# A change to a kernel

A Trainium2 kernel in raw Bass. Each change is traced through the code before it is run; then its result is given, and at the end why.

## The inputs

From the reference program:

~~~python
D_MODEL = 1024
BATCH = 1
SEQ = 512
DEPTH = 2
HEAD_DIM = 64
SWA_HEADS = 6
SWA_WIDTH = SWA_HEADS * HEAD_DIM
DILATED_BRANCHES = ((128, 1), (512, 4), (2048, 16))
SWA_BLOCK = 128
S5_CHANNELS = 256
S5_GROUP = 16
S5_GROUPS = S5_CHANNELS // S5_GROUP
S5_STATE = 64
S5_DT_MIN = 1e-3
S5_DT_MAX = 1e-1
MLA_HEADS = 6
MLA_NOPE = 64
MLA_ROPE = 32
MLA_QK = MLA_NOPE + MLA_ROPE
MLA_V = 64
MLA_WIDTH = MLA_HEADS * MLA_V
MLA_Q_LORA = 256
MLA_KV_LORA = 128
ROPE_THETA = 10000.0
ATTN_BLOCK = 128
D_MIX = SWA_WIDTH + S5_CHANNELS + MLA_WIDTH
IN_SPLITS = (SWA_WIDTH, SWA_WIDTH, SWA_WIDTH, S5_CHANNELS, MLA_Q_LORA, MLA_KV_LORA, MLA_ROPE)
IN_COLS = 3 * SWA_WIDTH + S5_CHANNELS + MLA_Q_LORA + MLA_KV_LORA + MLA_ROPE
T5_BUCKETS = 32
T5_MAX_DISTANCE = 2048
PEER_KEYS = 128
PEER_EXPERTS = PEER_KEYS * PEER_KEYS
PEER_HEADS = 8
PEER_TOPK = 16
PEER_DKEY = 256
PEER_BLOCK = 128
EPS = 1e-6
kernel_name = "hybrid_swa_s5_mla_peer_trunk"
~~~

The reference program's inputs, by name, type and shape:

~~~text
x: float32 [1, 512, 1024]
c: float32 [1, 1024]
w_in: float32 [2, 1024, 1824]
w_out: float32 [2, 1024, 1024]
mix_gain: float32 [2, 1024]
norm1_gain: float32 [2, 1024]
norm2_gain: float32 [2, 1024]
w_ada: float32 [2, 1024, 6144]
b_ada: float32 [2, 6144]
rel_bias: float32 [6, 32]
swa_q_gain: float32 [2, 64]
swa_k_gain: float32 [2, 64]
mla_q_lora_gain: float32 [2, 256]
mla_kv_lora_gain: float32 [2, 128]
w_uq: float32 [2, 256, 576]
w_ukv: float32 [2, 128, 768]
mla_q_gain: float32 [2, 96]
mla_k_gain: float32 [2, 96]
s5_a_re: float32 [2, 16, 64]
s5_a_im: float32 [2, 16, 64]
s5_b_re: float32 [2, 16, 64, 16]
s5_b_im: float32 [2, 16, 64, 16]
s5_c_re: float32 [2, 16, 16, 64]
s5_c_im: float32 [2, 16, 16, 64]
s5_d: float32 [2, 256]
s5_log_dt: float32 [2, 16]
w_glu: float32 [2, 256, 256]
b_glu: float32 [2, 256]
peer_wq: float32 [2, 1024, 2048]
peer_subkeys: float32 [2, 8, 2, 128, 128]
peer_u: float32 [2, 16384, 1024]
peer_v: float32 [2, 16384, 1024]
~~~

## The kernel

This version passes the check below. Parts that the changes do not touch are left out, as marked.

~~~python
import itertools
import math
from contextlib import ExitStack
import numpy as np
import concourse.bass as bass
from concourse import mybir
ALU = mybir.AluOpType
ACT = mybir.ActivationFunctionType
AX = mybir.AxisListType
F32 = mybir.dt.float32
I32 = mybir.dt.int32
U32 = mybir.dt.uint32
P = 128
D = 1024
KD = D // P
S = 512
T = S // P
DEPTH = 2
TILES = DEPTH * T
# ... lines 20 to 23 left out
GROUPS = 16
STATE = 64
GC = 16
SJ = GROUPS * STATE // P
# ... lines 28 to 35 left out
PH = 8
TOPK = 16
SLOTS = PH * TOPK
# ... lines 39 to 49 stand in the diff
EPS = 1e-6
BUCKETS = 32
# ... lines 52 to 65 left out
WIDE = 256
# ... lines 67 to 81 left out
    mult = sum(((dist >= 0) & (dist % dil == 0) & (dist <= window)).astype(np.float32)
               for window, dil in BRANCHES)
# ... lines 84 to 106 left out
class Link:
    def __init__(self, eng, own):
        self.eng, self.own, self.count = eng, own, {}
    def mark(self, ins, sem=None):
        sem = sem or self.own
        n = self.count[sem.name] = self.count.get(sem.name, 0) + 1
        ins.then_inc(sem, 1)
        return n
    def __call__(self, ins, sem=None):
        n = self.mark(ins, sem)
        self.eng.wait_ge(sem or self.own, n)
# ... lines 118 to 120 left out
        self.due = next(work, None)
# ... lines 122 to 125 left out
AHEAD = (4, 0, 1, 2, 3)
# ... lines 127 to 133 left out
def clocks():
    start, phase = [-LEAD], [0]
    for j in range(1, TILES + 1):
        start.append(max(phase[j - 1], start[j - 1] + PERIOD))
        phase.append(max(phase[j - 1] + PAIRS, start[j] + READY) if j < TILES else None)
    return start, phase
# ... lines 140 to 149 stand in the diff
def plain_pairs(m):
    return sum(m_ % PAIRS >= CROWDED for m_ in range(m + 1))
def at(j, step):
    return START[j] + step + (2 if step >= 4 else 0)
def early_lots(j):
    return lots_of(j)[:-1] if j + 1 < TILES else lots_of(j)
# ... lines 156 to 184 left out
def build(nc, a, out):
    outer = ExitStack()
    with outer:
        def sem(name):
            return outer.enter_context(nc.semaphore(name))
        top = FLOOR
        def place(name, shape, dt=F32, offset=None):
            nonlocal top
            size = -(-4 * math.prod(shape[1:]) // 32) * 32
            if offset is None:
                offset = top
                top += size
# ... lines 197 to 203 stand in the diff
        HT = place("HT", [P, KD, P])
        YT, SQ5, G5, YB = (place(s, [P, 2, P], offset=aside + 1024 * i) for i, s in enumerate(("YT", "SQ5", "G5", "YB")))
        KTS = place("KTS", [P, 3, S])
        KTM = place("KTM", [QK, HEADS, S])
        VS = place("VS", [P, T, SWA])
# ... lines 209 to 216 left out
        SKT = place("SKT", [P, 2, 2 * P])
# ... lines 218 to 228 left out
        MODC = place("MODC", [P, 2, 2, KD])
# ... lines 230 to 235 left out
        RN = place("RN", [P, 2])
        NMX = place("NMX", [P, 4])
# ... lines 238 to 244 stand in the diff
        ONE = place("ONE", [P, 8])
        base = top
        ZB = [place(f"ZB{i}", [P, 4, P], offset=base + 2048 * i) for i in range(7)]
        PB = place("PB", [P, 2, S], offset=base)
        PT = place("PT", [P, 2, S], offset=base + 4096)
        BM = place("BM", [P, 2, S], offset=base + 8192)
# ... lines 251 to 254 left out
        CT = place("CT", [P, 3, P], offset=base + 18432)
        QM = place("QM", [P, HEADS, QK], offset=base + 19968)
        KC = place("KC", [P, HEADS, QK], offset=base + 22272)
        UT = place("UT", [P, 2, P], offset=base + 24576)
        PRJ = place("PRJ", [P, 1184], offset=base + 25600)
# ... lines 260 to 268 stand in the diff
        SC = place("SC", [P, 2 * LATE, KEYS], offset=base)
        T1 = place("T1", [P, 2 * PH, TOPK], offset=base + 8192)
        I1 = place("I1", [P, 2 * PH, TOPK], U32, offset=base + 9216)
        I1f = place("I1f", [P, 2 * PH, TOPK], offset=base + 10240)
        B1 = place("B1", [P, PH, TOPK], offset=base + 11264)
        BC = place("BC", [P, PH, TOPK], U32, offset=base + 11776)
        EQ = place("EQ", [P, LOT, TOPK], offset=base + 12288)
        CA = place("CA", [P, STAIR], offset=base + 16384)
        B2 = place("B2", [P, 2, LOT], U32, offset=base + 17408)
# ... lines 278 to 294 stand in the diff
        wr = nc.alloc_sbuf_tensor_at("wr", [HEADS + 1, TOEP], F32, offset=FLOOR + 3136)
# ... lines 296 to 300 left out
        PS = outer.enter_context(nc.psum_tensor("PS", [P, 8, 512], F32))
        toep = nc.dram_tensor("toep", (HEADS + 1, TOEP), F32, kind="Internal").ap()
        skew = nc.dram_tensor("skew", (HEADS + 1, P, TOEP + 1), F32, kind="Internal").ap()
        xend = nc.dram_tensor("xend", (T, P, D), F32, kind="Internal").ap()
        ahead = nc.dram_tensor("ahead", (len(AHEAD), P, WIDE), F32, kind="Internal").ap()
        dve_step, act_step, route_step, gate_set = sem("dve_step"), sem("act_step"), sem("route_step"), sem("gate_set")
        consts, bias_in, lp_in, s5b_in, gb_in = (sem(s) for s in ("consts", "bias_in", "lp_in", "s5b_in", "gb_in"))
        rel_in, bias_rows, bias_copied, bias_stored, skew_in, exp_c, cbc_in = (
            sem(s) for s in ("rel_in", "bias_rows", "bias_copied", "bias_stored", "skew_in", "exp_c", "cbc_in"))
        w_in = [sem(f"w_in{b}") for b in range(2 + FIRST)]
        sk_in = [sem(f"sk_in{b}") for b in range(2)]
        bm_in = [sem(f"bm_in{b}") for b in range(2)]
        bm0_in = sem("bm0_in")
        ring_in = [sem(f"ring_in{b}") for b in range(RING)]
        w_done = sem("w_done")
        keep_in, keep_done = sem("keep_in"), sem("keep_done")
        ad_dot, ad_ev, ad_mm, ad_out, ad_gain, modc = (
            sem(s) for s in ("ad_dot", "ad_ev", "ad_mm", "ad_out", "ad_gain", "modc"))
        k_act, k_dve, bw_tp, bw_ev, tab_f, tab = (sem(f"s5_{s}") for s in ("k_act", "k_dve", "bw_tp", "bw_ev", "tab_f", "tab"))
# ... lines 320 to 325 stand in the diff
        n1_ss, n1_rs, n1_h, n1_tp, n1_ev = (sem(f"n1_{s}") for s in ("ss", "rs", "h", "tp", "ev"))
        u_ev, bu_mm, rotated, prod, y_mm, s5_y, s5_sq, s5_z, s5_th, s5_g, s5_gate, s5_yb = (
            sem(f"s5_{s}") for s in ("u_ev", "bu_mm", "rotated", "prod", "y_mm", "y", "sq", "z", "th", "g", "gate", "yb"))
        carried = sem("s5_carried")
        yb_tp, yb_ev, wi_ev = sem("yb_tp"), sem("yb_ev"), sem("wi_ev")
        sq_c, sq_q, at_rs, cn, cq_tp, ct_ev, swa_n, swa_tp, swa_ev, sq3, v_ev, prep_used, mla_n, mla_tp, mla_ev = (
            sem(f"at_{s}") for s in ("sq_c", "sq_q", "rs", "cn", "cq_tp", "ct_ev", "swa_n", "swa_tp", "swa_ev", "sq3",
                                     "v_ev", "prep_used", "mla_n", "mla_tp", "mla_ev"))
        lg, lmax, pexp, ptp, pev, omm, at_fin = (sem(f"at_{s}") for s in ("lg", "lmax", "pexp", "ptp", "pev", "omm", "fin"))
        mx_ss, mx_rs, mx_n, mx_tp, mx_ev, wo_res = (sem(f"mx_{s}") for s in ("ss", "rs", "n", "tp", "ev", "res"))
        n2_ss, n2_h, n2_tp, n2_ev = (sem(f"n2_{s}") for s in ("ss", "h", "tp", "ev"))
        q_mm, q_ev, s_ev, s_mm = sem("q_mm"), sem("q_ev"), sem("s_ev"), sem("s_mm")
        g_in, g_exp, idx_done = sem("g_in"), sem("g_exp"), sem("idx_done")
        dotted, squared, gated, diag_in, summed = (sem(f"v_{s}") for s in ("dotted", "squared", "gated", "diag_in", "summed"))
        sides_lo, sides_hi, folded, x_done = (sem(f"f_{s}") for s in ("sides_lo", "sides_hi", "folded", "x_done"))
# ... lines 341 to 348 left out
        slot, turn, before, held = [], [], [], {}
# ... lines 350 to 359 left out
        def ahead_sums(r):
            return (XM, H2)[r % 2][:, 1, :]
# ... lines 362 to 372 stand in the diff
            if c[2] // 4 < 2:
# ... lines 374 to 376 left out
        def ada_kept(eng, m):
            if ada_order[m][2] // 4 == 4:
                eng.wait_ge(ad_gain, gain_count[m])
            else:
                eng.wait_ge(ad_out, out_count[m])
        def sp_program(sp):
# ... lines 383 to 401 left out
            def keep(l):
                if l:
                    sp.wait_ge(keep_done, KEPT * T * l)
# ... lines 405 to 426 left out
            def load_s5(l):
                sp.dma_start(S5P[:, :, :].rearrange("p i j -> p (i j)"), a["p_s5a"][l]).then_inc(s5b_in, 16)
                sp.dma_start(STP[:, :], a["c_steps"]).then_inc(s5b_in, 16)
                sp.dma_start(BRI[:, :, :, :].rearrange("p c j g -> p (c j g)"), a["p_s5b"][l]).then_inc(s5b_in, 16)
                sp.dma_start(CW[:, :, :, :].rearrange("p c j g -> p (c j g)"), a["p_s5c"][l]).then_inc(s5b_in, 16)
            def store_f(k):
                sp.wait_ge(x_done, k + 1)
                dst = xend[k] if k < T else out[0, (k - T) * P:(k - T + 1) * P, :]
                sp.dma_start(dst, HM[:, :]).then_inc(xf_out, 16)
            def load_x(j):
# ... lines 437 to 440 left out
                else:
                    sp.wait_ge(xf_out, 16 * (j - T + 1))
                    src = xend[j - T]
                sp.dma_start(XM[:, j % 2, :], src).then_inc(xm_in, 16)
# ... lines 445 to 458 left out
            load_s5(0)
# ... lines 460 to 466 stand in the diff
            chunk(order[7])
            chunks_ahead(3)
            for q in range(4):
                sp.dma_start(NG[32 * q:32 * q + 32, :],
                             a["norm2_gain"][1, q * WIDE:(q + 1) * WIDE].partition_broadcast(32)).then_inc(ng_in, 16)
# ... lines 472 to 477 left out
            sp.dma_start(bass.AP(skew.tensor, 0, [[TOEP + 1, P], [P * (TOEP + 1), HEADS + 1], [1, TOEP]]),
                         bass.AP(toep.tensor, 0, [[0, P], [TOEP, HEADS + 1], [1, TOEP]])).then_inc(skew_in, 16)
            for j in range(TILES):
                l, t = divmod(j, T)
                mine = order[16:18] if j == 0 else order[number[("wi", j, 0)]:number[("glu", j, 0)] + 1]
                late = order[number[("glu", j, 0)] + 1:number[("wq", j, 0)]]
                for c in mine:
                    if c == ("wi", T, 2):
                        sp.wait_ge(mx_ev, 8 * j)
                        sp.dma_start(LP[:, :], a["p_lp"][l]).then_inc(lp_in, 16)
# ... lines 488 to 494 stand in the diff
                    if c == ("wi", j, 1):
                        load_x(j)
                        if j == T:
# ... lines 498 to 500 left out
                    if c == ("uk", 1, 0):
# ... lines 502 to 508 stand in the diff
                for c in late[:early]:
# ... lines 510 to 580 left out
        def pe_program(pe):
# ... lines 582 to 602 left out
            def ada_dot(c):
# ... lines 604 to 606 left out
                row = 24 * c[1] + c[2]
# ... lines 608 to 627 left out
            def reduce_ahead(r):
# ... lines 629 to 634 left out
                row = 24 + 4 * AHEAD[r]
                for q in range(4):
                    last = pe.matmul(PS[32 * q:32 * q + 32, r % 4, 0:WIDE], ONE[:, 0:1].to_broadcast([P, 32]),
                                     ahead_sums(r)[:, q * WIDE:(q + 1) * WIDE], start=True, stop=(AHEAD[r] < 2), skip_group_check=True)
                if AHEAD[r] >= 2:
                    for q in range(4):
                        last = pe.matmul(PS[32 * q:32 * q + 32, r % 4, 0:WIDE],
# ... lines 642 to 647 stand in the diff
                    for c in range(2):
                        last = pe.transpose(PS[:, 6 + h, c * P:(c + 1) * P],
                                            BBS[:, c, 4 * h:4 * h + 4, :].rearrange("p j g -> p (j g)"), eye)
                    last.then_inc(bw_tp, 1)
            def tile(j):
# ... lines 653 to 656 left out
                pe.wait_ge(q_ev, PH * j) if j else pe.wait_ge(ad_out, 8)
# ... lines 658 to 676 left out
                pe.wait_ge(bw_ev, 2 * (l + 1))
# ... lines 678 to 833 left out
                for k in range(KD):
                    last = pe.transpose(PS[:, 4 + k // 4, k % 4 * P:(k % 4 + 1) * P], HM[:, k * P:(k + 1) * P], eye)
                    if k % 4 == 3:
                        last.then_inc(mx_tp, 1)
                for i in range(4):
                    yield at(j, 35 + i)
                    if i < KEPT:
                        pe.wait_ge(keep_in, 16 * KEPT * (l + 1))
# ... lines 842 to 846 left out
                    if i == 0:
# ... lines 848 to 865 stand in the diff
                                        H2[:, j % 2, k * P:(k + 1) * P], eye)
                    if k % 4 == 3:
                        last.then_inc(n2_tp, 1)
                def score(i):
                    m = PH * j + i
# ... lines 871 to 878 stand in the diff
                    last.then_inc(s_mm, 1)
                for i in range(PH):
                    yield at(j, 42 + 1.5 * i)
                    m, n = PH * j + i, number[("wq", j, i)]
# ... lines 883 to 892 left out
                    if j == 0 and i == 5:
# ... lines 894 to 899 stand in the diff
                pe.wait_ge(rel_in, 48)
# ... lines 901 to 907 left out
            def pair(k, i):
                m = PAIRS * k + i
                n = 2 * m
                if m == 0:
                    pe.wait_ge(ahead_ev, len(AHEAD) - 1)
                    pe.wait_ge(ahead_gain, 1)
                pe.wait_ge(diag_in, n + 2)
                for c in range(2):
                    if k > 0 and i == 0:
                        pe.wait_ge((sides_lo, sides_hi)[c], k)
                    for q in range(2):
                        row = ring[(n + q) % RING]
                        for r in range(2):
                            half = (r + q) % 2 * HALF
                            mm = pe.matmul(PS[half:half + HALF, 2 * c + r, :],
                                           DIAG[r * HALF:(r + 1) * HALF, (n + q) % DIAGS, :],
                                           row[r * HALF:(r + 1) * HALF, D + c * 512:D + (c + 1) * 512],
                                           start=(i == 0), stop=(i == PAIRS - 1), skip_group_check=True)
                        if c == 1:
# ... lines 927 to 932 stand in the diff
                        last = pe.matmul(PS[r * HALF:(r + 1) * HALF, 6 + c, :], fold[:, :], SIDES[:, c, r, :],
# ... lines 934 to 945 left out
        def act_program(act):
            link = Link(act, act_step)
            def first_columns():
                for i in range(9):
                    if i < 8:
# ... lines 951 to 953 left out
                        act.activation(ADP[:, :], PS[:, 4 + 2 * (i % 2), 0:WIDE], ACT.Copy).then_inc(ad_ev, 1)
                    if i >= 1:
                        act.wait_ge(ad_mm, i)
                        r, at_ = divmod(i - 1, 4)
                        act.activation(MODC[:, 0, r, 2 * at_:2 * at_ + 2], PS[:, 5 + 2 * ((i - 1) % 2), 0:4:2],
                                       ACT.Copy).then_inc(ad_out, 1)
                    yield
            def ada_take(c):
# ... lines 962 to 964 left out
                act.activation(ADP[:, :], PS[:, 6, WIDE:2 * WIDE], ACT.Copy).then_inc(ad_ev, 1)
            def ada_keep(c, bank):
                m, l, r, at_ = ada_number[c], c[1], c[2] // 4, c[2] % 4
                if r == 4:
                    return
                act.wait_ge(ad_mm, m + 1)
# ... lines 971 to 979 stand in the diff
                act.activation(dt, S5P[:, 2, :], ACT.Exp).then_inc(k_act, 1)
                yield "rates"
                act.wait_ge(k_dve, 3 * l + 1)
                act.activation(MAG[:, l, :], tmp, ACT.Exp).then_inc(k_act, 1)
                act.wait_ge(k_dve, 3 * l + 2)
                act.activation(sn, w, ACT.Sin, scale=TWO_PI).then_inc(k_act, 1)
                act.activation(s2, w, ACT.Sin, scale=TWO_PI / 2).then_inc(k_act, 1)
                yield "turns"
                act.wait_ge(tab_f, l + 1)
                link(act.activation(CS[:, :, :], SN[:, :, :], ACT.Sin, scale=TWO_PI / 2))
                yield "half"
                act.activation(SN[:, :, :], SN[:, :, :], ACT.Sin, scale=TWO_PI).then_inc(tab, 1)
                yield "sine"
                link(act.activation(CS[:, :, :], CS[:, :, :], ACT.Square, scale=math.sqrt(2.0)))
                yield "square"
                act.activation(CS[:, :, :], CS[:, :, :], ACT.Copy, scale=-1.0, bias=1.0).then_inc(tab, 1)
            def keep_ahead(r):
                if r == 0:
                    act.wait_ge(ahead_gain, 1)
                else:
# ... lines 1000 to 1002 left out
                    act.activation(STG[:, r % 2, :], PS[:, r % 4, 0:WIDE], ACT.Copy).then_inc(ahead_ev, 1)
                    act.wait_ge(ahead_ev, r)
                act.dma_start(ahead[r], STG[:, r % 2, :]).then_inc(ahead_out[r % 2], 16)
            def gates(j, g):
                act.wait_ge(g_in, lots_before(j) + g + 1)
                h0, h1 = lots_of(j)[g]
                gate = GATE[:, j % 2, TOPK * h0:TOPK * h1]
                act.activation(gate, gate, ACT.Exp).then_inc(g_exp, 1)
            def bw_evac(l):
                for h in range(2):
                    act.wait_ge(bw_tp, 2 * l + h + 1)
                    act.activation(BW[:, :, h, :], PS[:, 6 + h, 0:2 * P], ACT.Copy).then_inc(bw_ev, 1)
# ... lines 1015 to 1040 left out
            def tile(j):
# ... lines 1042 to 1061 left out
                for i in range(1, 8):
# ... lines 1063 to 1065 left out
                    if i == 1:
                        dst = PRJ[:, 768:1024]
                    elif i == 2:
                        dst = PRJ[:, 1024:1184]
                    elif i < 6:
                        dst = PRJ[:, (i - 3) * WIDE:(i - 2) * WIDE]
                    else:
                        dst = VS[:, t, (i - 6) * 192:(i - 5) * 192]
# ... lines 1074 to 1134 left out
                def evac(i):
# ... lines 1136 to 1138 left out
                        act.wait_ge(omm, m - 1)
                    act.activation(PT[:, i % 2, 0:width], PS[:, 6, 0:width], ACT.Copy).then_inc(pev, 1)
# ... lines 1141 to 1147 stand in the diff
                        act.activation(PB[:, i % 2, 0:width], PB[:, i % 2, 0:width], ACT.Exp, scale=-1.0,
                                       bias=NMX[:, i % 4:i % 4 + 1], accum_out=DEN[:, i:i + 1]).then_inc(pexp, 1)
# ... lines 1150 to 1164 left out
                for c, lo, hi in ((0, 0, SWA), (1, SWA, SWA + S5C), (2, SWA + S5C, D)):
                    act.wait_ge(at_fin, 2 * j + (1, 1, 2)[c])
                    act.activation(SQ[:, lo:hi], HM[:, lo:hi], ACT.Square, accum_out=V0[:, c:c + 1]).then_inc(mx_ss, 1)
                yield at(j, 33)
                act.wait_ge(mx_rs, j + 1)
                for c, lo, hi in ((0, 0, SWA), (1, SWA, SWA + S5C), (2, SWA + S5C, D)):
                    act.activation(HM[:, lo:hi], HM[:, lo:hi], ACT.Copy, scale=RS[:, c:c + 1]).then_inc(mx_n, 1)
                yield at(j, 34)
                for k in range(KD):
                    if k % 4 == 0:
# ... lines 1175 to 1188 stand in the diff
                                   ACT.Copy).then_inc(n2_ev, 1)
                def score_ev(i):
                    act.wait_ge(s_mm, PH * j + i + 1)
                    dst = SC[:, 2 * i:2 * i + 2, :].rearrange("p h n -> p (h n)") if i < LATE else SKT[:, i % 2, :]
                    act.activation(dst, PS[:, 6 + i % 2, 0:WIDE], ACT.Copy).then_inc(s_ev, 1)
                due = [(b, g) for g, b in enumerate(gate_clock(j)[:-1])]
                for i in range(PH + 1):
# ... lines 1196 to 1201 left out
                    if i < PH:
                        act.wait_ge(w_done, number[("wq", j, i)] + 1)
                        if i >= 2:
                            act.wait_ge(s_mm, PH * j + i - 1)
                        act.activation(QP[:, i % 2, :], PS[:, 4 + i % 2, 0:WIDE], ACT.Copy).then_inc(q_ev, 1)
                    if i >= 1:
                        score_ev(i - 1)
                    if j == 0 and i == 6:
# ... lines 1210 to 1218 stand in the diff
                act.activation(ccol[:, 1, :], ccol[:, 0, :], ACT.Exp, scale=-1.0).then_inc(exp_c, 1)
                first8 = first_columns()
                next(first8)
                head(0, 0)
                next(tables0)
# ... lines 1224 to 1283 left out
        def dve_program(dve):
# ... lines 1285 to 1297 left out
            def once():
# ... lines 1299 to 1303 left out
                dve.tensor_copy(CBC[:, :, :], ccol[:, 0, :].unsqueeze(2).to_broadcast([P, KD, 32])).then_inc(cbc_in, 1)
# ... lines 1305 to 1312 left out
            def column_scale(l):
                if l == 0:
                    dve.wait_ge(ad_out, ada_done(0, 1))
                else:
                    dve.wait_ge(modc_in, 16 * 2 * KD)
                link(dve.tensor_tensor(MODC[:, l, :, :], MODC[:, l, :, :], G1C[:, l, 0:2, :], ALU.add))
                dve.scalar_tensor_tensor(MODC[:, l, 1, :], MODC[:, l, 1, :], 1.0, G1C[:, l, 2, :],
# ... lines 1320 to 1329 stand in the diff
                link(dve.tensor_scalar(LQ[:, 0:1], LP[:, LP_SQ:LP_SQ + 1], -HD ** -0.5, None, ALU.mult))
                link(dve.tensor_scalar(LQ[:, 1:2], LP[:, LP_MQ:LP_MQ + 1], -QK ** -0.5, None, ALU.mult))
                link(dve.tensor_scalar(LQ[:, 2:4], LP[:, LP_BG:LP_BG + 2], 0.5, None, ALU.mult))
            def setup(l):
# ... lines 1334 to 1422 left out
            def tile(j):
# ... lines 1424 to 1549 left out
                tables = setup(1) if j == T - 1 else None
                late = lot(j - 1, len(lots_of(j - 1)) - 1) if j else iter(())
                next(late, None)
                for i in range(2 * HEADS + 1):
# ... lines 1554 to 1561 left out
                    if i == 2:
                        dve.wait_ge(s5_gate, j + 1)
# ... lines 1564 to 1570 stand in the diff
                    dve.wait_ge(lg, m + 1)
                    if j == 0:
# ... lines 1573 to 1604 left out
                for i in range(4):
                    yield at(j, 36 + i)
                    cols = slice(i * WIDE, (i + 1) * WIDE)
                    if i < KEPT:
                        dve.wait_ge(keep_done, KEPT * j + i + 1)
# ... lines 1610 to 1638 stand in the diff
                routed += 1
                ins.then_inc(route_step, 1)
            def top16(values, tops, places):
                for half in range(2):
                    part = slice(8 * half, 8 * half + 8)
# ... lines 1644 to 1650 left out
            def lot(j, g):
# ... lines 1652 to 1655 left out
                if h0 >= LATE and j + 1 < TILES:
                    t1, i1, i1f, b1, bc2, eq, ca, b2, b2f, ex = T1L, I1L, I1fL, B1L, BCL, EQL, CAL, B2L, B2fL, EXL
                    mine, both = slice(0, nh), slice(0, 2 * nh)
                else:
                    t1, i1, i1f, b1, bc2, eq, ca, b2, b2f, ex = T1, I1, I1f, B1, BC, EQ, CA, B2, B2f, EX
                    mine, both = slice(h0, h1), slice(2 * h0, 2 * h1)
                for h in range(h0, h1):
                    o = mine.start + h - h0
                    for side in range(2):
                        yield
                        if side == 0:
                            dve.wait_ge(s_ev, PH * j + h + 1)
# ... lines 1668 to 1747 left out
            def pair(k, i):
# ... lines 1749 to 1752 left out
                for q in range(2):
                    n = 2 * m + q
                    dve.wait_ge(ring_in[n % RING], 16 * (n // RING + 1))
                    row = ring[n % RING][:, 0:D]
# ... lines 1757 to 1762 left out
            def finish(k):
                dve.wait_ge(folded, k + 1)
                if k >= 1:
# ... lines 1766 to 1772 stand in the diff
            feed = Feed(background())
            feed.upto(-1)
            for k in range(TILES):
# ... lines 1776 to 1782 left out
        with nc.Block() as block:
            @block.sync
            def _(sp):
                sp_program(sp)
            @block.gpsimd
            def _(pool):
                pool_program(pool)
            @block.tensor
            def _(pe):
                pe_program(pe)
            @block.scalar
            def _(act):
                act_program(act)
            @block.vector
            def _(dve):
                dve_program(dve)
def kernel(**inputs):
# ... lines 1800 to 1823 left out
    def cols(w, n):
# ... lines 1825 to 1863 left out
~~~

## The check

Each version is built for the chip and then run in the instruction-level simulator with its race detector on. The run must end, and the outputs must be finite and agree with the reference within bounds. A version can fail by a data race, a semaphore race, a deadlock, NaN or inf, wrong values, a read of memory that it has not written, or a refusal by the build. The simulator fills memory that was never written with NaN and refuses most reads of bytes that still belong to an earlier tile.

## Change 1, to the kernel above

~~~diff
--- before.py
+++ after.py
@@ -39,11 +39,12 @@
 BATCH = 2
 STEEP = 4
 STAIR = STEEP * TOPK + (TOPK - STEEP) * STEEP
-GROUPS_OF = [(1, 1, 2, 2, 2)] + [(BATCH,) * (PH // BATCH)] * (TILES - 1)
-LOT = BATCH * TOPK
+LARGEST = 3
+GROUPS_OF = [(1, 1, 2, 3, 1)] + [(2, 2, 3, 1)] * (TILES - 1)
+LOT = LARGEST * TOPK
 PAIRS = SLOTS // 2
 RING = 8
-KEPT = 2
+KEPT = 3
 FIRST = 4
 DIAGS = 4
 HALF = P // 2
@@ -140,10 +141,10 @@
 LEAD = 58
 READY = 58
 PERIOD = 64
-LATE = PH - BATCH
-ROUTE_AT, ROUTE_TURN, ROUTE_RATES = 44.5, 56.5, (3.2, 1.9)
+LATE = PH - 1
+ROUTE_AT, ROUTE_TURN, ROUTE_RATES = 44.5, 56.5, (3.2, 2.4)
 HEAD_COSTS, LOT_COSTS = (1.7, 1.7, 3.3), (1.0, 2.2, 3.4)
-LATE_AT = (0, 1, 2, 4, 5, 6, 8, 10, 12)
+LATE_AT = (1, 3, 5, 8, 10, 12)
 LATE_GATE = 9
 START, PHASE = clocks()
 CROWDED = 14
@@ -197,7 +198,8 @@
             assert offset + size <= CEILING, (name, offset, size)
             return nc.alloc_sbuf_tensor_at(name, shape, dt, offset=offset)
         ringbuf = place("ringbuf", [P, RING, 2 * D])
-        MOD = place("MOD", [P, 4, D])
+        MOD = place("MOD", [P, D])
+        ROWS = place("ROWS", [P, 3, WIDE])
         XM = place("XM", [P, 2, D])
         H2 = place("H2", [P, 2, D])
         aside = top
@@ -238,7 +240,7 @@
         DEN = place("DEN", [P, 2 * HEADS])
         RDN = place("RDN", [P, 2 * HEADS])
         Y, SQY, TH, G, W = (place(f"v_{s}", [P, (RING + 1) // 2, 2]) for s in ("y", "sq", "th", "g", "w"))
-        SU = place("SU", [P, BATCH])
+        SU = place("SU", [P, LARGEST])
         eye = CPK[:, CP_EYE:CP_EYE + P]
         SEL = CPK[:, CP_SEL:CP_SEL + P]
         ring = [ringbuf[:, b, :] for b in range(RING)]
@@ -260,9 +262,9 @@
         R7 = place("R7", [P, 7, ROPE], offset=base + 30336)
         HM = place("HM", [P, D], offset=base + 31232)
         KR = place("KR", [P, 1, ROPE], offset=base + 35328)
-        BRI = place("BRI", [P, 2, SJ, 32], offset=base + 18432)
-        BBS = place("BBS", [P, 2, SJ, 32], offset=base + 20480)
-        BT = place("BT", [P, SJ, 32], offset=base + 22528)
+        BRI = place("BRI", [P, 2, SJ, 32], offset=base + 18944)
+        BBS = place("BBS", [P, 2, SJ, 32], offset=base + 20992)
+        BT = place("BT", [P, SJ, 32], offset=base + 23040)
         S5P = place("S5P", [P, 3, SJ], offset=base + 35328)
         STP = place("STP", [P, P], offset=base + 35456)
         K5 = place("K5", [P, 14, SJ], offset=base + 35968)
@@ -278,17 +280,17 @@
         B2f = place("B2f", [P, 2, LOT], offset=base + 17920)
         EX = place("EX", [P, 2, LOT], offset=base + 18432)
         late_at = base + 24576
-        EQL = place("EQL", [P, LOT, TOPK], offset=late_at)
-        T1L = place("T1L", [P, 2 * BATCH, TOPK], offset=late_at + 2048)
-        I1L = place("I1L", [P, 2 * BATCH, TOPK], U32, offset=late_at + 2304)
-        I1fL = place("I1fL", [P, 2 * BATCH, TOPK], offset=late_at + 2560)
-        B1L = place("B1L", [P, BATCH, TOPK], offset=late_at + 2816)
-        BCL = place("BCL", [P, BATCH, TOPK], U32, offset=late_at + 2944)
-        B2L = place("B2L", [P, 2, LOT], U32, offset=late_at + 3072)
-        B2fL = place("B2fL", [P, 2, LOT], offset=late_at + 3328)
-        EXL = place("EXL", [P, 2, LOT], offset=late_at + 3584)
+        EQL = place("EQL", [P, TOPK, TOPK], offset=late_at)
+        T1L = place("T1L", [P, 2, TOPK], offset=late_at + 2048)
+        I1L = place("I1L", [P, 2, TOPK], U32, offset=late_at + 2304)
+        I1fL = place("I1fL", [P, 2, TOPK], offset=late_at + 2560)
+        B1L = place("B1L", [P, 1, TOPK], offset=late_at + 2816)
+        BCL = place("BCL", [P, 1, TOPK], U32, offset=late_at + 2944)
+        B2L = place("B2L", [P, 2, TOPK], U32, offset=late_at + 3072)
+        B2fL = place("B2fL", [P, 2, TOPK], offset=late_at + 3328)
+        EXL = place("EXL", [P, 2, TOPK], offset=late_at + 3584)
         CAL = place("CAL", [P, STAIR], offset=late_at + 3840)
-        QP = place("QP", [P, 2, WIDE], offset=base + 18944)
+        QP = place("QP", [P, 2, WIDE], offset=base + 28160)
         SIDES = place("SIDES", [P, 2, 2, S], offset=base + 18944)
         rows = nc.alloc_sbuf_tensor_at("rows", [BUCKETS + 2, TOEP], F32, offset=FLOOR + 0)
         sel = nc.alloc_sbuf_tensor_at("sel", [BUCKETS + 2, HEADS + 1], F32, offset=FLOOR + 2560)
@@ -320,6 +322,7 @@
         ahead_in = [sem(f"ahead_in{b}") for b in range(AHEAD_SLOTS)]
         ahead_step, ahead_acc, ahead_mm, ahead_ev, ahead_gain, ng_in, one_set = (
             sem(f"ah_{s}") for s in ("step", "acc", "mm", "ev", "gain", "ng_in", "one_set"))
+        rows_mm, g1_ev = sem("rows_mm"), sem("g1_ev")
         ahead_out = [sem(f"ahead_out{b}") for b in range(2)]
         modc_in, mod_in = sem("modc_in"), sem("mod_in")
         xm_in, xf_out = sem("xm_in"), sem("xf_out")
@@ -362,11 +365,8 @@
         def ahead_stored(eng):
             for b in range(2):
                 eng.wait_ge(ahead_out[b], 16 * len(AHEAD[b::2]))
-        def ahead_row(r, k=None):
-            at_ = AHEAD.index(r) * P * WIDE
-            if k is None:
-                return bass.AP(ahead.tensor, at_, [[0, P], [32 * WIDE, 4], [1, WIDE]])
-            return bass.AP(ahead.tensor, at_ + 32 * WIDE * (k // 2) + P * (k % 2), [[1, P], [1, 1]])
+        def ahead_column(r, k):
+            return bass.AP(ahead.tensor, AHEAD.index(r) * P * WIDE + 32 * WIDE * (k // 2) + P * (k % 2), [[1, P], [1, 1]])
         def ada_done(l, r):
             return out_count[ada_number[("ada", l, 4 * r + 3)]]
         def ada_dotted(eng, c):
@@ -460,7 +460,9 @@
             for i in range(2, 6):
                 chunk(order[i])
             sp.dma_start(LP[:, :], a["p_lp"][0]).then_inc(lp_in, 16)
-            sp.dma_start(MOD[:, 1, :], a["norm2_gain"][0, :].partition_broadcast(P)).then_inc(gb_in, 16)
+            for q in range(4):
+                sp.dma_start(ROWS[32 * q:32 * q + 32, 1, :],
+                             a["norm2_gain"][0, q * WIDE:(q + 1) * WIDE].partition_broadcast(32)).then_inc(gb_in, 16)
             sp.wait_ge(bias_copied, 2)
             sp.dma_start(toep, wr[:, :]).then_inc(bias_stored, 16)
             chunk(order[6])
@@ -488,7 +490,7 @@
                         sp.wait_ge(wo_res, 4 * j)
                         sp.wait_ge(n2_h, j)
                         for i, r in enumerate((2, 4, 3)):
-                            sp.dma_start(MOD[:, i, :].rearrange("p (q c) -> p q c", q=4), ahead_row(r)).then_inc(mod_in, 16)
+                            sp.dma_start(ROWS[:, i, :], ahead[AHEAD.index(r)]).then_inc(mod_in, 16)
                     chunk(c)
                     if c == ("wi", 1, 1):
                         sp.wait_ge(ahead_mm, len(AHEAD))
@@ -502,7 +504,7 @@
                         ahead_stored(sp)
                         for i in range(2):
                             for k in range(KD):
-                                sp.dma_start(MODC[:, 1, i, k:k + 1], ahead_row(i, k),
+                                sp.dma_start(MODC[:, 1, i, k:k + 1], ahead_column(i, k),
                                              allow_slow_non_contiguous=True).then_inc(modc_in, 16)
                 n = (t + 1) * P
                 early = FIRST if j == 0 else 0
@@ -642,6 +644,8 @@
                                          eye[0:ADA_ROWS, row + q:row + q + 1].to_broadcast([ADA_ROWS, 32]),
                                          ADB[:, :], start=False, stop=True, skip_group_check=True)
                 last.then_inc(ahead_mm, 1)
+            def spread(i, q, dst):
+                return pe.matmul(dst, eye[:, 32 * q:32 * q + 1].to_broadcast([P, P]), ROWS[:, i, :], start=True, stop=True)
             def setup(l):
                 pe.wait_ge(k_dve, 3 * (l + 1))
                 for h in range(2):
@@ -848,18 +852,28 @@
                         pe.wait_ge(bw_ev, 2 * (l + 1))
                         pe.wait_ge(mx_ev, KD * (j + 1))
                         pe.wait_ge(at_fin, 2 * (j + 1))
+                        pe.wait_ge(ad_out, ada_done(0, 2)) if l == 0 else pe.wait_ge(mod_in, 48)
+                        for q in range(4):
+                            last = spread(0, q, PS[:, 4 + q // 2, q % 2 * WIDE:(q % 2 + 1) * WIDE])
+                        last.then_inc(rows_mm, 1)
                     if i >= 2:
                         pe.wait_ge(wo_res, 4 * j + i - 1)
                     for k in range(KD):
                         last = pe.matmul(PS[:, 6 + i % 2, 0:WIDE], HT[:, k, :], wt[:, k * WIDE:(k + 1) * WIDE],
                                          start=(k == 0), stop=(k == KD - 1))
                     last.then_inc(used, 1)
+                yield at(j, 40)
+                pe.wait_ge(wo_res, 4 * (j + 1))
+                if j == 0:
+                    pe.wait_ge(ad_gain, 4)
+                    pe.wait_ge(ad_out, ada_done(0, 3))
+                for i in (1, 2):
+                    for q in range(4):
+                        last = spread(i, q, PS[:, 2 + 2 * i + q // 2, q % 2 * WIDE:(q % 2 + 1) * WIDE])
+                last.then_inc(rows_mm, 1)
                 yield at(j, 41)
                 if j == 0:
                     reduce_ahead(3)
-                if j == T - 1:
-                    pe.wait_ge(wo_res, 4 * (j + 1))
-                    setup(1)
                 pe.wait_ge(n2_h, j + 1)
                 for k in range(KD):
                     last = pe.transpose(PS[:, 4 + k // 4, k % 4 * P:(k % 4 + 1) * P],
@@ -871,8 +885,6 @@
                     pe.wait_ge(q_ev, m + 1)
                     pe.wait_ge(sk_in[m % 2], 16 * (m // 2 + 1))
                     pe.wait_ge(s_ev, m - 1) if i >= 2 else pe.wait_ge(wo_res, 4 * (j + 1))
-                    if j == T - 1 and i < 2:
-                        pe.wait_ge(bw_ev, 2 * (l + 2))
                     for h in range(2):
                         last = pe.matmul(PS[:, 6 + i % 2, h * P:(h + 1) * P], QP[:, i % 2, h * P:(h + 1) * P],
                                          SKT[:, m % 2, h * P:(h + 1) * P], start=True, stop=True)
@@ -894,6 +906,10 @@
                         reduce_ahead(4)
                 yield at(j, 42 + 1.5 * PH)
                 score(PH - 1)
+                if j == T - 1:
+                    yield at(j, 55)
+                    pe.wait_ge(s_ev, PH * (j + 1))
+                    setup(1)
             def background():
                 yield at(0, 0)
                 pe.wait_ge(bias_in, 16)
@@ -927,6 +943,8 @@
                             mm.then_inc(summed, 1)
             def fold_sides(k):
                 pe.wait_ge(s_ev, PH * min(k + 2, TILES))
+                if k == T - 2:
+                    pe.wait_ge(bw_ev, 4)
                 for c in range(2):
                     pe.wait_ge((sides_lo, sides_hi)[c], k + 1)
                     for r in range(2):
@@ -971,9 +989,12 @@
                 if r < 2:
                     act.activation(MODC[:, l, r, 2 * at_:2 * at_ + 2], PS[:, bank, WIDE:WIDE + 4:2],
                                    ACT.Copy).then_inc(ad_out, 1)
+                elif r < 4:
+                    mine = slice(32 * at_, 32 * at_ + 32)
+                    act.activation(ROWS[mine, 2 * r - 4, :], PS[mine, bank, WIDE:2 * WIDE], ACT.Copy).then_inc(ad_out, 1)
                 else:
-                    act.activation(MOD[:, (2, 4, 3, 5).index(r), at_ * WIDE:(at_ + 1) * WIDE],
-                                   PS[:, bank, WIDE:2 * WIDE], ACT.Copy).then_inc(ad_out, 1)
+                    act.activation(MOD[:, at_ * WIDE:(at_ + 1) * WIDE], PS[:, bank, WIDE:2 * WIDE],
+                                   ACT.Copy).then_inc(ad_out, 1)
             def setup(l):
                 dt, tmp, w, sn, s2 = (K5[:, i, :] for i in range(5))
                 act.wait_ge(s5b_in, 64 * (l + 1))
@@ -1141,7 +1162,7 @@
                 tables = setup(1) if j == T - 1 else None
                 for i in range(2 * HEADS + 2):
                     yield at(j, 19 + i)
-                    if tables and i in (4, 8):
+                    if tables and i in (8, 12):
                         next(tables, None)
                     if i < 2 * HEADS:
                         act.wait_ge(lmax, 12 * j + i + 1)
@@ -1175,14 +1196,15 @@
                         act.wait_ge(mx_tp, 2 * j + k // 4 + 1)
                     act.activation(HT[:, k, :], PS[:, 4 + k // 4, k % 4 * P:(k % 4 + 1) * P], ACT.Copy,
                                    scale=LP[:, LP_MIX + k:LP_MIX + k + 1]).then_inc(mx_ev, 1)
+                yield at(j, 35)
+                act.wait_ge(rows_mm, 2 * j + 1)
+                act.activation(HM[:, :].rearrange("p (b c) -> p b c", b=2), PS[:, 4:6, :], ACT.Copy).then_inc(g1_ev, 1)
                 yield at(j, 39)
                 act.wait_ge(wo_res, 4 * (j + 1))
                 act.activation(SQ[:, :], XM[:, j % 2, :], ACT.Square, accum_out=VN[:, 1:2]).then_inc(n2_ss, 1)
                 yield at(j, 41)
                 if j == 0:
                     keep_ahead(3)
-                if tables:
-                    bw_evac(1)
                 for b in range(2):
                     act.wait_ge(n2_tp, 2 * j + b + 1)
                     act.activation(HT[:, 4 * b:4 * b + 4, :].rearrange("p k n -> p (k n)"), PS[:, 4 + b, :],
@@ -1210,9 +1232,15 @@
                         keep_ahead(4)
                     if tables and i % 2:
                         next(tables, None)
+                if tables:
+                    due.append((at(j, 55), None))
+                    due.sort(key=lambda item: item[0])
                 for b, g in due:
                     yield b
-                    gates(j, g)
+                    if g is None:
+                        bw_evac(1)
+                    else:
+                        gates(j, g)
             def background():
                 yield at(0, 0)
                 act.wait_ge(consts, 64)
@@ -1320,10 +1348,11 @@
                                          ALU.add, ALU.mult).then_inc(modc, 1)
             def row_gain(c, bank):
                 m, l, at_ = ada_number[c], c[1], c[2] % 4
-                row = MOD[:, 1, at_ * WIDE:(at_ + 1) * WIDE]
-                dve.wait_ge(gb_in, 16)
+                mine = slice(32 * at_, 32 * at_ + 32)
+                row = ROWS[mine, 1, :]
+                dve.wait_ge(gb_in, 64)
                 dve.wait_ge(ad_mm, m + 1)
-                link(dve.scalar_tensor_tensor(row, PS[:, bank, WIDE:2 * WIDE], 1.0, row, ALU.add, ALU.mult), ad_gain)
+                link(dve.scalar_tensor_tensor(row, PS[mine, bank, WIDE:2 * WIDE], 1.0, row, ALU.add, ALU.mult), ad_gain)
             def columns(j):
                 l = j // T
                 dve.wait_ge(lp_in, 16 * (l + 1))
@@ -1564,7 +1593,7 @@
                         dve.wait_ge(s5_g, j + 1)
                         dve.scalar_tensor_tensor(YB[:, :, :], SQ5[:, :, :], 1.0, G5[:, :, :], ALU.add, ALU.mult)\
                             .then_inc(s5_yb, 1)
-                    if tables and i in (7, 9, 11):
+                    if tables and i == 11:
                         next(tables, None)
                     m = 12 * j + i
                     b = 7 * (j - 1) + min(i, HEADS)
@@ -1610,29 +1639,33 @@
                     else:
                         dve.wait_ge(w_done, number[("wo", j, i)] + 1)
                     if i == 0:
-                        dve.wait_ge(ad_out, ada_done(0, 2)) if l == 0 else dve.wait_ge(mod_in, 48)
-                        dve.wait_ge(mx_tp, 2 * (j + 1))
+                        dve.wait_ge(g1_ev, j + 1)
                     res = HM[:, cols]
-                    link(dve.tensor_tensor(res, PS[:, 6 + i % 2, 0:WIDE], MOD[:, 0, cols], ALU.mult))
+                    link(dve.tensor_tensor(res, PS[:, 6 + i % 2, 0:WIDE], res, ALU.mult))
                     dve.tensor_tensor(XM[:, j % 2, cols], XM[:, j % 2, cols], res, ALU.add).then_inc(wo_res, 1)
                     add_ahead(j, (2, 2, 1, 0)[i])
                     if tables:
                         next(tables, None)
                 yield at(j, 40)
-                for _ in tables or ():
-                    pass
                 h2 = H2[:, j % 2, :]
                 dve.wait_ge(n2_ss, j + 1)
                 link(dve.tensor_scalar(VN[:, 1:2], VN[:, 1:2], 1.0 / D, EPS, ALU.mult, ALU.add))
                 link(rsqrt(VN[:, 1:2], RN[:, 1:2], 1))
-                if l == 0:
-                    dve.wait_ge(ad_out, ada_done(0, 3))
+                dve.wait_ge(rows_mm, 2 * (j + 1))
                 dve.wait_ge(wo_res, 4 * (j + 1))
                 if j == 1:
                     dve.wait_ge(ahead_mm, len(AHEAD))
-                link(dve.scalar_tensor_tensor(h2, XM[:, j % 2, :], RN[:, 1:2], MOD[:, 1, :], ALU.mult, ALU.mult))
-                dve.tensor_tensor(h2, h2, MOD[:, 2, :], ALU.add).then_inc(n2_h, 1)
+                halves = h2.rearrange("p (b c) -> p b c", b=2)
+                link(dve.scalar_tensor_tensor(halves, XM[:, j % 2, :].rearrange("p (b c) -> p b c", b=2), RN[:, 1:2],
+                                              PS[:, 4:6, :], ALU.mult, ALU.mult))
+                dve.tensor_tensor(halves, halves, PS[:, 6:8, :], ALU.add).then_inc(n2_h, 1)
                 add_ahead(j, 2 * KD)
+                if tables:
+                    for i in range(3):
+                        next(tables, None)
+                        yield at(j, 41.5 + i)
+                    for _ in tables:
+                        pass
                 yield from route(j)
             def step(ins):
                 nonlocal routed
@@ -1766,7 +1799,7 @@
                     dve.wait_ge(xf_out, 16 * k)
                 dve.wait_ge(ad_out, ada_done(k // T, 5))
                 sums = PS[:, 6:8, :]
-                link(dve.tensor_tensor(sums, sums, MOD[:, 3, :].rearrange("p (b c) -> p b c", b=2), ALU.mult))
+                link(dve.tensor_tensor(sums, sums, MOD[:, :].rearrange("p (b c) -> p b c", b=2), ALU.mult))
                 dve.tensor_tensor(HM[:, :].rearrange("p (b c) -> p b c", b=2),
                                   XM[:, k % 2, :].rearrange("p (b c) -> p b c", b=2), sums, ALU.add).then_inc(x_done, 1)
             ahead_sum = sum_ahead()
~~~

### Trace

1. Hunks in order.
- Lots become (1,1,2,3,1) in tile 0 and (2,2,3,1) after; LOT 48; KEPT 3.
- LATE 7; LATE_AT has six entries; route rate 2.4.
- MOD shrinks to one row; ROWS [P,3,256] is new; SU has 3 columns.
- BRI, BBS and BT move up 512 bytes; the late buffers shrink to one head; QP moves to base+28160.
- Semaphores rows_mm and g1_ev are new; ahead_row becomes ahead_column.
- gb_in and mod_in loads go to ROWS.
- PE: spread() into banks 4-5 at wo i=0 and into 4-7 at step 40; setup(1) moves to step 55; fold_sides(2) waits bw_ev.
- ACT: ROWS/MOD evacuations, the gain copy into HM, setup at i=8 and 12, bw_evac at step 55.
- DVE: row_gain on 32 partitions, wo and h2 read the spread rows, setup drains after h2.

2. Space. MOD fell from 16384 to 4096 bytes and ROWS adds 3072, freeing 9216. If the kept weights hold one 8 KiB chunk each (their place line is left out), KEPT 3 adds 8192, a net saving. SU pads to 32 bytes either way.

3. Do the larger lot buffers collide? EQ is 48*16*4 = 3072, 12288 to 15360, below CA at 16384. B2 is 384 bytes to 17792, B2f to 18304, EX to 18816, all below 18944. SC needs 14*512 = 7168, below T1 at 8192. Disjoint among themselves.

4. QP at 28160 to 30208 overlaps EXL (28160) and CAL (28416 to 28864). Is that ordered? The late lot of tile j waits `s_ev, PH*j+h+1` with h=7, which follows score(7), the last QP reader. In the next tile QP is written after wq matmuls, which follow n2_h, incremented by DVE after the late lot in its queue. LATE_AT ends at i=12, before step 40. QP also overlaps PRJ, whose use precedes attention. Ordered both ways.

5. Late lot shape: nh=1, so `both` is slice(0,2) and T1L has two rows; EQL has 16 rows for 16 slots. Passing tile 0 already had one-head lots under LOT=32, so lot code must slice by size. Yields per lot should be 3 per head plus 3: 9 for two heads, 6 for one, matching both LATE_AT tuples; the tail 8, 10, 12 is identical, so LATE_GATE 9 stays consistent. For head 7 score_ev writes SKT slot 1 after s_mm of the matmul that read it. The SP release of SKT is left out.

6. Is ROWS fully defined before a spread? A one-hot matmul sums over 128 partitions, so NaN anywhere would spoil it. In layer 0, row 0 gets four ACT writes at partitions 32*at_, covered by `ada_done(0, 2)`. Row 1 gets four 32-partition DMAs (DVE waits gb_in 64) and four row_gain updates, and PE waits ad_gain 4. Row 2 comes from r=3 (2*3-4=2), covered by `ada_done(0, 3)`. Layer 1: three full [P,WIDE] loads, mod_in 48. Partition 32q holds columns q*256 on, as reduce_ahead writes `PS[32*q:32*q + 32, ...]`; eye column 32q selects it. Values and coverage agree.

7. Operand rules. Each spread output is 256 fp32, half a bank. start=True on the second half clears the bank's bits but not its data, and nothing accumulates afterwards, as the Trainium skill's PSUM page states. DVE's h2 operations each take one PSUM tensor input. row_gain's slices start at the same quadrant in SBUF and PSUM. The broadcast stationary form is already used in reduce_ahead. Legal.

8. PSUM order, tile j. First spread: PE has waited mx_ev 8(j+1), so banks 4-5 are evacuated. ACT waits rows_mm 2j+1, copies to HM, increments g1_ev. DVE waits g1_ev j+1 before using HM. The second spread waits wo_res 4(j+1), which follows DVE's use of the ACT copy, hence the read of banks 4-5, and all wo reads of 6-7. DVE waits rows_mm 2(j+1): 2, 8 and 16 for j=0, 3, 7, exactly two increments a tile. Then n2_h holds PE's transposes off banks 4-5, and scores come later in the same queue. No bank overlap found.

9. The dropped `mx_tp` wait on DVE: HM is now overwritten first by ACT, which waited mx_tp in its k loop and rows_mm, so PE's transposes have read HM. DVE follows g1_ev. Closed.

10. Can the new ACT wait deadlock? rows_mm needs PE wo i=0, which needs ad_out for r=2 in layer 0. The ACT ada_keep calls are left out; they must stand before step 35 in ACT's queue. Formerly DVE needed the same count at step 36. The printed lines neither place them late nor prove them early. At step 40 PE needs r=3 and r=4; h2 formerly needed them at step 40 too, before PE's n2_h wait at 41.

11. Setup(1) handshake. ACT i=8 does the Exp. At i=12 it waits k_dve 4 and 5, with only one DVE resume before, at i=11. If that first piece did not reach k_dve 5, the next resume would be behind DVE's `finish(1)`, which needs ACT's later evac step: a cycle. The DVE setup body is left out. ACT yields once between dt and both waits, which suits one DVE piece producing both, but this is not shown. ACT's tab_f wait falls in the score loop, where DVE runs on after h2 without needing scores: formerly DVE drained setup before n2_h, so it cannot wait for ACT's later pieces.

12. Setup memory now lives during routing: BRI 18944-20992, BBS to 23040, BT to 23552. EX ends at 18816 and QP starts at 28160, so both are clear. SIDES, 18944-27136, overlaps. SIDES(2) comes at clock 192 or later: phases are 0, 64, 128, 192, and START[3]=134, so at(3,55)=191. PE's transposes of BBS come at 191, about when the last pair of k=2 is issued. On ACT, a SIDES write after bw_evac(1) is ordered by bw_tp. A DVE write would need summed after the transposes in PE's queue. The writers are left out, so this remains a risk without a printed fault.

13. PSUM at step 55: setup waits s_ev 32, so 6-7 are evacuated. fold_sides(2) waits bw_ev 4 and tile 4 waits bw_ev 2(l+1)=4. The removed waits before score i<2 belonged to the old position. `due` is sorted, so ACT's clocks stay monotone; bw_evac's wait is met by PE once k_dve reaches 6, which DVE does before routing.

14. Reload of ROWS at j=T waits n2_h j, which implies both tile 3 spreads were consumed. MOD keeps only r=5, read in finish. Names agree.

15. Weighing: the buffer, PSUM and semaphore chains that are printed close. The riskiest new access is the spread into banks 4-7 with the DVE read, closed by `dve.wait_ge(rows_mm, 2 * (j + 1))` and n2_h. The open risks are the SIDES/BBS overlap and the setup handshake, both resting on hidden lines. The forecast is a pass.

Verdict before the run: it passes the check (chance of passing: 70 in 100).

### Result

The version passed the check. It also gave the right result on a Trainium2 chip.

## Why change 1 passed

A near version failed with a data race:

~~~text
PsumBankConflict: PSUM bank conflict (core 0): DVE READ(PS) and the earlier PE WRITE(PS) both use PSUM bank 6, partitions 0-31, and nothing orders them: the earlier instruction is PE instruction #3300 and engine DVE is only synchronized with PE instructions through #3290.
Prior Instruction I-9210 :  PE Matmult out=[dt.float32@PS_set+3200:[[4096, 128], [1, 128]]] in=[dt.float32@CPK_72_set:[[440, 128], [1, 128]], dt.float32@BBS_122_set+256:[[512, 128], [1, 128]]] start_tensor_calc=True stop_tensor_calc=True is_transpose=True tile_size=(128, 128) tile_position=(0, 0)  update:S[s5_bw_tp]++1
[cut]
~~~

From that version to this one (the hunks that bear on the fault; 12 others are left out):

~~~diff
--- before.py
+++ after.py
@@ -874,7 +875,4 @@
                 if j == 0:
                     reduce_ahead(3)
-                if j == T - 1:
-                    pe.wait_ge(wo_res, 4 * (j + 1))
-                    setup(1)
                 pe.wait_ge(n2_h, j + 1)
                 for k in range(KD):
@@ -911,4 +907,8 @@
                 yield at(j, 42 + 1.5 * PH)
                 score(PH - 1)
+                if j == T - 1:
+                    yield at(j, 55)
+                    pe.wait_ge(s_ev, PH * (j + 1))
+                    setup(1)
             def background():
                 yield at(0, 0)
@@ -944,4 +944,6 @@
             def fold_sides(k):
                 pe.wait_ge(s_ev, PH * min(k + 2, TILES))
+                if k == T - 2:
+                    pe.wait_ge(bw_ev, 4)
                 for c in range(2):
                     pe.wait_ge((sides_lo, sides_hi)[c], k + 1)
~~~

The change makes PSUM banks 6-7 hold the spread shift row until DVE adds it to H2. The printed place where this could most easily break is PE's `setup(1)`, whose transposes also write banks 6 and 7 (`PS[:, 6 + h, ...]`).

In the near version, tile T-1 ran `setup(1)` right after the second spread and before `pe.wait_ge(n2_h, j + 1)`. Its waits were wo_res and k_dve 6. Neither covers `dve.tensor_tensor(halves, halves, PS[:, 6:8, :], ALU.add)`. The part of the message shown does not name the DVE instruction, but wo_res covers the reads of banks 6-7 in the wo loop, which leaves this add, and the message says that nothing orders the two. PE #3300 is a BBS transpose updating s5_bw_tp, and the bank 6 DVE read is synchronized with PE only through #3290, likely the last spread, which increments rows_mm.

In this version `setup(1)` stands after `score(PH - 1)`. PE has by then passed n2_h, which that add increments. `pe.wait_ge(s_ev, PH * (j + 1))`, 32, also covers ACT's score reads. In `fold_sides`, `pe.wait_ge(bw_ev, 4)` keeps the fold off banks 6-7 until ACT has evacuated the transposes.

Before the change the old position was safe: the add read MOD from SBUF.

The rule comes from the message: two engines' accesses to one bank and quadrant must be ordered. The skill's PSUM page agrees.

The trace in hindsight. The forecast was right. Steps 8 and 13 decided it together: n2_h before later PE writes, then s_ev 32 before `setup(1)`. Neither says that the setup transposes would hit DVE's shift read in the old place; step 13 only says the removed waits "belonged to the old position".

Step 12 is false in "BT to 23552": SJ is 8, so BT takes 1024 bytes, 23040 to 24064. It still ends below late_at, 24576.

Steps 4, 5, 10, 11 and 12 lean partly on left-out lines. The pass settles, for the runs made, the doubts over the SIDES/BBS overlap, the setup handshake and the place of the ada_keep calls.

To carry over. When an operand moves from SBUF into PSUM banks, list every other writer of those banks on the matmul queue, occasional setup transposes included, and check that each comes after a wait that covers the new reader.
